# A change to a kernel

A Trainium2 kernel in raw Bass. Each change is traced through the code before it is run; then its result is given, and at the end why.

## The inputs

From the reference program:

~~~python
D_MODEL = 1024
BATCH = 1
SEQ = 256
DEPTH = 2
CHUNK = 64
HEAD_DIM = 64
N_MIX_HEADS = D_MODEL // HEAD_DIM
MEM_HEADS = 4
SELF_HEADS = N_MIX_HEADS - MEM_HEADS
SWA_KV_HEADS = 3
SWA_GROUP = SELF_HEADS // SWA_KV_HEADS
WINDOW = 128
WINDOW_CHUNKS = WINDOW // CHUNK
ROT_DIM = HEAD_DIM // 4
ROT_HALF = ROT_DIM // 2
ROPE_THETA = 500000.0
FOX_BLOCK = 128
MEM_LEN = 256
D_FF = ((8 * D_MODEL // 3 + 127) // 128) * 128
N_EXPERTS = 8
TOP_K = 2
EXPERT_BLOCK = 128
LN_EPS = 1e-5
NEG = -1e30
ATTN_SCALE = HEAD_DIM ** -0.5
DN_ALPHA = (2.0 * DEPTH) ** 0.25
DN_BETA = (8.0 * DEPTH) ** -0.25
N_SWA_LAYERS = (DEPTH + 1) // 2
N_FOX_LAYERS = DEPTH // 2
SWA_IN = (SELF_HEADS + 2 * SWA_KV_HEADS + MEM_HEADS) * HEAD_DIM
FOX_IN = (3 * SELF_HEADS + MEM_HEADS) * HEAD_DIM + SELF_HEADS
N_META = 16
ROPE_THETA_2 = 10000.0
EPS = 1e-6
A_HEADS = 4
A_DK = 128
A_DV = 128
A_CONV = 4
B_HEADS = 4
B_DH = 128
IDX_HEADS = 8
IDX_DIM = 64
TOPK_MAX = 256
TOPK_DIV = 4
Q_BLOCK = 64
def setup_inputs(seed=0):
    out = dict(first_inputs(seed))
    for name, value in second_inputs(seed + 1).items():
        if name != "x":
            out[name + "_2"] = value
    return out
def setup_inputs(seed=0):
    import zlib
    import numpy as np
    out = dict(_drawn_inputs(seed))
    spreads = {}
    factors = {'attn_sinks': 8.0,
     'a_out_norm_2': 5.472,
     'q_norm_2': 8.0,
     'k_norm_2': 8.0,
     'kidx_norm_2': 4.041,
     'norm_ffn_2': 2.687}
    for name, (base, spread) in spreads.items():
        noise = np.random.default_rng([zlib.crc32(name.encode()), seed]).standard_normal(out[name].shape)
        drawn = base * np.exp(spread * noise) if base else spread * noise
        out[name] = __import__('jax').numpy.asarray(drawn.astype(out[name].dtype))
    for name, factor in factors.items():
        out[name] = (out[name] * factor).astype(out[name].dtype)
    return out
~~~

## The kernel

This version passes the check below. Parts that the changes do not touch are left out, as marked.

~~~python
from contextlib import ExitStack, nullcontext
import numpy as np
import concourse.bass as bass
from concourse import mybir
F32 = mybir.dt.float32
F32R = mybir.dt.float32r
I32 = mybir.dt.int32
ALU = mybir.AluOpType
ACT = mybir.ActivationFunctionType
AX = mybir.AxisListType
D = 1024
KT = 8
S = 256
NM = 16
T2 = S + NM
FF = 2816
FT = FF // 128
# ... lines 18 to 20 left out
SCALE = 0.125
# ... lines 22 to 49 left out
        self.sem, self.n, self.value = sem, 0, {}
    def up(self, name=None):
        self.n += 1
        if name is not None:
            self.value[name] = (self.sem, self.n)
        return self.sem, 1
    def at(self, name):
        return self.value[name] if Steps.counted else self.value.get(name, (self.sem, 0))
    def last(self):
        return self.sem, self.n
    def same(self, name, other):
        self.value[name] = other
class Stage:
    def __init__(self, sem, name, engines="pe act dve"):
        steps = {e: Steps(sem(f"{name}_{e}")) for e in engines.split()}
        self.pe, self.act, self.dve, self.pool = (steps.get(e) for e in ("pe", "act", "dve", "pool"))
        self.all = list(steps.values())
# ... lines 67 to 75 left out
    def take(self, engine, name, *ends, keep=False):
        i = self.row.pop(0)
        assert name not in self.named, name
        self.named.add(name)
        for steps, step in self.ends[i]:
            engine.wait_ge(*steps.at(step))
        self.ends[i] = ends
        self.place[name] = i
        if not keep:
            self.row.append(i)
        return self.views[i]
    def give(self, name):
        self.row.append(self.place[name])
    def of(self, name):
        return self.views[self.place[name] if Steps.counted else self.place.get(name, 0)]
# ... lines 91 to 104 left out
    def wait_ge(self, sem, value):
        if self.seen.get(sem, 0) < value:
            self.e.wait_ge(sem, value)
            self.seen[sem] = value
# ... lines 109 to 111 left out
def build(nc, a):
    ctx = ExitStack()
    with ctx:
        def sb(name, shape, dt=F32):
            return ctx.enter_context(nc.sbuf_tensor(name, shape, dt))
        def sem(name):
            return ctx.enter_context(nc.semaphore(name))
# ... lines 119 to 124 left out
        rX = sb("rX", [128, KT * T2])
        sq_at = (nc.sbuf_base + 31) // 32 * 32
        sq = sb("sq", [128, KT * T2])
        mX_at = (nc.sbuf_base + 31) // 32 * 32
        mX = sb("mX", [128, KT, T2])
        TM = sb("TM", [128, 8, T2])
        sm = sb("sm", [128, 512])
# ... lines 132 to 134 left out
        def at(name, shape, dt, off):
            return nc.alloc_sbuf_tensor_at(name, shape, dt, offset=base + 4 * (off + NR * CH + 2 * KT * T2))
# ... lines 137 to 144 left out
        mH = at("mH", [128, KT, T2], F32R, FT * T2 + NW2 - 2 * KT * T2)
        mL = at("mL", [128, KT, T2], F32R, FT * T2 + NW2 - KT * T2)
# ... lines 147 to 161 left out
        banks = [ctx.enter_context(nc.psum_tensor(f"pb{i}", [128, 512], F32)) for i in range(8)]
        ring_sems = [sem(f"ring{i}_landed") for i in range(NR)]
        mem_landed = sem("mem_landed")
        inputs_landed = sem("inputs_landed")
        out_written = sem("out_written")
        w_high = Steps(sem("w_high_act"))
        w_low = Steps(sem("w_low_dve"))
        w_used = Steps(sem("w_used_pe"))
        mem = Stage(sem, "mem")
# ... lines 171 to 177 stand in the diff
        fox = Stage(sem, "fox")
        router = Stage(sem, "router")
        dense = Stage(sem, "dense_experts")
        moe = Stage(sem, "experts")
        joined = Steps(sem("experts_done_dve"))
        rms = Stage(sem, "rms_norm")
        pj = Stage(sem, "projections")
        sc_ = Stage(sem, "delta_scalars")
        da = Stage(sem, "delta_a", "pe act dve pool")
        db = Stage(sem, "delta_b", "pe act dve pool")
        ix = Stage(sem, "sparse_attention")
        tail = Stage(sem, "mixer_tail", "pe act dve pool")
        PB = Slots(banks)
        act_rows = Slots([TM[:, i, :] for i in range(4)])
        dve_rows = Slots([TM[:, i, :] for i in range(4)])
        turned = Slots([TM[:, i, :] for i in range(4, 6)])
        squares = Slots([TM[:, i, :] for i in range(3)])
# ... lines 195 to 200 left out
        def C(name, i=0, w=None, p=128):
            o = AT[name] + i
            return pk[0:p, o:o + (w if w is not None else dict(FIELDS)[name])]
# ... lines 204 to 216 left out
        for layer in range(2):
            for c in range(2):
                cols(a["w_mem_kv"][layer], 256 * c, 256 * c + 256)
        for layer in range(2):
# ... lines 221 to 243 left out
        for layer in range(2):
# ... lines 245 to 258 left out
            def take(self, cut):
                c = self.c
                self.c += 1
                while self.ahead <= min(c + NH - 1, self.limit - 1):
                    cut(self.ahead)
                    self.ahead += 1
                return c
# ... lines 266 to 295 left out
        qn, kn, vn = [], [], []
        for layer in range(2):
            ar = Areas(FT * T2 - (1024 if layer == 0 else 0))
            qn.append(ar.area(8 * S).rearrange("p (k t) -> p k t", k=8))
            kn.append(ar.area((3 if layer == 0 else 6) * S).rearrange("p (k t) -> p k t", t=S))
            vn.append(ar.area(2 * (192 if layer == 0 else 768)).rearrange("p (t n) -> p t n", t=2))
        cq = ar.area(24).rearrange("p (t n) -> p t n", t=2)
        R = ar.area(12 * S).rearrange("p (h t) -> p h t", t=S)
        ck = ar.area(2 * S)
# ... lines 305 to 311 stand in the diff
            heads[0].append(dict(q=qn[0][p0:p0 + 64, i // 2, :], k=kn[0][p0:p0 + 64, i // 4, :],
                                 v=[vn[0][:, t, 64 * (i // 4):64 * (i // 4) + 64] for t in range(2)],
                                 kind="swa", head=i, tile=i // 2))
            heads[1].append(dict(q=qn[1][p0:p0 + 64, i // 2, :], k=kn[1][p0:p0 + 64, i // 2, :],
                                 v=[vn[1][:, t, 64 * i:64 * i + 64] for t in range(2)],
                                 kind="fox", head=i, tile=i // 2))
        for layer in range(2):
            for i in range(4):
                p0 = 64 * (i % 2)
                heads[layer].append(dict(q=qn[layer][p0:p0 + 64, 6 + i // 2, :], k=kv_k[layer][p0:p0 + 64, i // 2, :],
                                         v=[kv_v[layer][:, t, 64 * i:64 * i + 64] for t in range(2)],
                                         kind="mem", head=i, tile=6 + i // 2))
        gs = sm[:, 312:320]
        gT = sq[0:8, 0:S]
        lo = sm[:, 200:216].rearrange("p (t n) -> p t n", t=2)
        ex = sm[:, 280:296].rearrange("p (t n) -> p t n", t=2)
        eq = sm[:, 232:248].rearrange("p (t n) -> p t n", t=2)
# ... lines 329 to 347 left out
        set_a = [four(rX[:, 512 * i:512 * i + 512]) for i in range(4)] + \
            [four(sq[:, 512 * i:512 * i + 512]) for i in range(4)] + [four(kv1[:, 0:512])]
        set_b = [four(W2[:, NW2 - 512 * (i + 1):NW2 - 512 * i]) for i in range(8)] + [four(w_extra)]
        St = four(kv1[:, 512:1024])
        sml = sm[:, 320:368].rearrange("p (t n) -> p t n", t=3)
        gb = sm[:, 368:380].rearrange("p (t n) -> p t n", t=3)
        be = sm[:, 380:392].rearrange("p (t n) -> p t n", t=3)
        sa = sm[:, 392:404].rearrange("p (t n) -> p t n", t=3)
        gc = sm[:, 404:416].rearrange("p (t n) -> p t n", t=3)
        ge = sm[:, 416:428].rearrange("p (t n) -> p t n", t=3)
        gl = sm[:, 428:440].rearrange("p (t n) -> p t n", t=3)
        gk = sm[:, 440:452].rearrange("p (t n) -> p t n", t=3)
        ea = sm[:, 452:456]
# ... lines 361 to 368 stand in the diff
        mix_of = {"a": (da, set_a), "b": (db, set_b)}
        def tensor_program(pe):
            turn = Turn()
            def mm(out, lhsT, rhs, start, stop, **kw):
                return pe.e.matmul(out, lhsT, rhs, start=start, stop=stop, **kw)
# ... lines 374 to 377 left out
            def tr(out, in_, n):
                return pe.e.transpose(out, in_, C("ident", 0, n, n))
            def take(kt, n):
                c = turn.take(lambda c: None)
                assert plan[c][1:3] == (kt, n), (c, plan[c][1:3], kt, n)
                pe.wait_ge(*w_low.at(c))
                if not plan[c][3]:
                    return c, chunk_view(small_w, c), None
                return c, chunk_view(wH[c % NH], c), chunk_view(ringL[c % NR], c)
            def product(keys, x, t0, t1, steps, name, ends, ready=None):
                c, h, l = take(KT, 128 * len(keys))
                for i, key in enumerate(keys):
                    bank = PB.take(pe, name(key), ends(key), keep=True)
                    for k in range(KT):
                        if ready is not None and i == 0:
                            pe.wait_ge(*ready(k))
                        c_ = slice(128 * i, 128 * i + 128)
# ... lines 395 to 437 left out
            def swa_projections():
                late = []
                def turn_last():
                    for key in late:
                        bank = PB.take(pe, ("swa turned", key), (swa.dve, ("turned", key)))
                        pe.wait_ge(*swa.act.at(("raw", key)))
                        mm(bank[:, 0:S], C("rot1"), act_rows.of(("swa", key))[:, 0:S], True, True).then_inc(
                            *swa.pe.up(("turned", key)))
                    late.clear()
                for n, keys in enumerate(swa_order):
                    strand = product(keys, n_, NM, T2, swa.pe, lambda key: ("swa", key),
                                     lambda key: (swa.act, ("raw", key)),
# ... lines 450 to 454 left out
                        if key not in (6, 7):
                            late.append(key)
                    run(strand)
                rows(192, n_, [A_, B_], swa.pe, lambda i: ("swa v", i), lambda i: (swa.dve, ("v", i)))
# ... lines 459 to 502 stand in the diff
                    pe.wait_ge(*res(k))
                    ins = mm(bank[:, 0:S], C("mean"), r3[:, k, NM:T2], k == 0, k == KT - 1)
                ins.then_inc(*ln.pe.up(("mu", li)))
                bank = PB.take(pe, ("var", li), (ln.act, ("sd", li)))
                for k in range(KT):
                    pe.wait_ge(*ln.act.at(("square", li, k)))
                    ins = mm(bank[:, 0:S], C("mean"), q3[:, k, NM:T2], k == 0, k == KT - 1)
                ins.then_inc(*ln.pe.up(("var", li)))
            def ffn_in(f, steps, x_low, t0, t1):
                n = t1 - t0
                for u in range(FT // 2):
                    bk = []
                    for i in range(4):
                        end = (steps.act, ("silu", f, 2 * u + i)) if i < 2 else (steps.dve, ("prod", f, 2 * u + i - 2))
                        if steps is ffn and f >= 2 and i < 2:
                            end = (steps.dve, ("conv", f, 2 * u + i))
                        bk.append(PB.take(pe, ("ffn", f, u, i, steps is dense), end))
                    for z in range(2):
                        c, h, l = take(4, 512)
                        for i, bank in enumerate(bk):
                            for k in range(4):
                                if u == 0 and i == 0 and x_low is not None:
                                    pe.wait_ge(*x_low(4 * z + k))
                                c_ = slice(128 * i, 128 * i + 128)
# ... lines 527 to 584 left out
            def dense_experts():
# ... lines 586 to 594 left out
                for e_ in range(NE):
                    ffn_in(e_, dense, None, NM, T2)
                    bk = [PB.take(pe, ("dense out", e_, i), (dense.dve, ("sum", e_, 2 * i + 1))) for i in range(4)]
                    for c in range(FT // 2):
# ... lines 599 to 601 left out
                        for g in range(KT):
                            out = bk[g // 2][:, 256 * (g % 2):256 * (g % 2) + 256]
                            for k in range(2):
                                kk = 2 * c + k
                                c_ = slice(128 * g, 128 * g + 128)
# ... lines 607 to 610 left out
            def experts():
# ... lines 612 to 617 left out
                def gather(e_):
# ... lines 619 to 637 left out
                    for t in range(2):
                        ins = mm(bank[:, 256:257], Pe[:, t, :], ex[:, t, e_:e_ + 1], t == 0, t == 1,
                                 skip_group_check=True)
# ... lines 641 to 708 left out
            def mixer(L):
# ... lines 710 to 937 left out
                def attention():
# ... lines 939 to 947 left out
                    for t in (1, 2):
                        t0, t1 = tiles[t]
                        for q_ in range(2):
# ... lines 951 to 953 left out
                            for h in range(4 * q_, 4 * q_ + 4):
                                p0 = 64 * (h % 2)
                                cc = 256 * ((h // 2) % 2)
                                ins = mm(bks[h % 2][:, cc:cc + 256], iq[p0:p0 + 64, h // 2, t0:t1],
                                         ik[p0:p0 + 64, NM:T2], (h // 2) % 2 == 0, (h // 2) % 2 == 1,
                                         skip_group_check=True)
# ... lines 960 to 975 left out
                    for i in range(n_u + 2):
# ... lines 977 to 994 left out
                        if i >= 2:
                            h, t = units[i - 2]
                            n = tiles[t][1] - tiles[t][0]
                            pt = pt2.of((L, i - 2))
# ... lines 999 to 1006 left out
                for pr in range(4):
                    c, h, l = take(KT, 256)
                    for i in range(2):
                        g = 2 * pr + i
                        for z in (1, 0):
                            bank = PB.take(pe, ("branch", L, g, z), (tail.dve, ("gated", L, g, z)))
                            pe.wait_ge(*tail.dve.at(("low", L, z)))
                            for k in range(4):
                                kk = 4 * z + k
                                c_ = slice(128 * i, 128 * i + 128)
# ... lines 1017 to 1067 left out
        def scalar_program(act):
            turn = Turn()
            def f(out, x, func, **kw):
                return act.e.activation(out, x, func, **kw)
            def copy(out, x, **kw):
                return act.e.activation(out, x, ACT.Copy, **kw)
            def high(c):
# ... lines 1075 to 1079 left out
            def take():
                turn.take(high)
            def memory():
                for k in (0, 4):
                    act.wait_ge(mem_landed, 16)
                    copy(mH[:, k:k + 4, 0:S], sq_mem[:, k:k + 4, :]).then_inc(*mem.act.up(("high", k)))
                for layer in range(2):
                    take()
                    for key in range(2):
                        act.wait_ge(*mem.pe.at(("mem k", layer, key)))
                        copy(kv_k[layer][:, key, :], PB.of(("mem k", layer, key))[:, 0:S]).then_inc(
                            *mem.act.up(("k", layer, key)))
                    take()
            def x_split():
                for k in range(KT):
                    copy(nH[:, k, NM:T2], hX[:, k, NM:T2]).then_inc(*start.act.up(k))
            def rope_table():
                act.wait_ge(*rope.dve.at("angle"))
                f(sin1, TM[:, 4, 0:S], ACT.Sin)
                f(TM[:, 3, 0:S], TM[:, 4, 0:S], ACT.Sin, scale=0.5).then_inc(*rope.act.up("sin"))
            def swa_projections():
                for keys in swa_order:
                    take()
                    for key in keys:
# ... lines 1104 to 1138 stand in the diff
                f(sm[:, 504:505], C("eps5"), ACT.Sqrt)
                for k in range(KT):
                    act.wait_ge(*ln.dve.at(("centered", li, k)))
                    f(q3[:, k, NM:T2], r3[:, k, NM:T2], ACT.Square).then_inc(*ln.act.up(("square", li, k)))
                act.wait_ge(*ln.pe.at(("var", li)))
                f(sd[:, 0:S], PB.of(("var", li))[:, 0:S], ACT.Sqrt, bias=C("eps5")).then_inc(*ln.act.up(("sd", li)))
                g, b = ("ln_attn_g", "ln_attn_b") if li % 2 == 0 else ("ln_ffn_g", "ln_ffn_b")
                for k in range(KT):
                    i = li // 2 * 8 + k
                    act.wait_ge(*ln.dve.at(("scaled", li, k)))
                    f(hX[:, k, NM:T2], r3[:, k, NM:T2], ACT.Identity, scale=C(g, i, 1), bias=C(b, i, 1)).then_inc(
                        *ln.act.up(("x", li, k)))
                    if split:
                        f(nH[:, k, NM:T2], r3[:, k, NM:T2], ACT.Identity, scale=C(g, i, 1), bias=C(b, i, 1)).then_inc(
                            *ln.act.up(("high", li, k)))
# ... lines 1154 to 1171 left out
            def conv_in(f_):
                def high_parts(u):
                    for g in range(2):
                        j = 2 * u + g
                        act.wait_ge(*ffn.dve.at(("prod", f_, j)))
                        copy(hH[:, j, :], dve_rows.of(("s", f_, j))).then_inc(*ffn.act.up(("h high", f_, j)))
# ... lines 1178 to 1189 left out
                for _ in range(2 * KT):
                    take()
            def fox_projections():
                for c in range(6):
                    take()
# ... lines 1195 to 1207 stand in the diff
                act.wait_ge(*fox.act.last())
                f(lg, lg, ACT.Exp, scale=-1.0).then_inc(*fox.act.up())
                act.wait_ge(*fox.act.last())
                f(lg, lg, ACT.Ln, bias=1.0).then_inc(*fox.act.up("ln"))
                for h in range(12):
                    act.wait_ge(*fox.pe.at(("R", h)))
                    copy(R[:, h, :], PB.of(("fox R", h))[:, 0:S]).then_inc(*fox.act.up(("R", h)))
                fox.act.same("ready", fox.act.last())
            def route():
                take()
                act.wait_ge(*router.dve.at("shifted"))
                f(ex, ex, ACT.Exp).then_inc(*router.act.up("exp"))
# ... lines 1220 to 1227 left out
            def experts():
# ... lines 1229 to 1262 left out
                def down_all(e_):
# ... lines 1264 to 1275 left out
                    for half in range(2):
                        copy(ymH[:, 512 * half:512 * half + 512], PB.of(("down", e_, half))[:, :],
                             scale=gs[:, e_ % 2:e_ % 2 + 1]).then_inc(*moe.act.up(("y", e_, half)))
# ... lines 1279 to 1298 left out
            def mixer(L):
# ... lines 1300 to 1310 left out
                def projections():
                    def pair(c, evacuate):
# ... lines 1313 to 1317 left out
                    def conv(key):
                        act.wait_ge(*pj.pe.at(("conv", L, key)))
                        copy(qkv[:, key, :], PB.of(("conv", L, key))[:, 0:T2],
                             scale=C("conv_a", (L * 12 + key) * 4 + 3, 1)).then_inc(*pj.act.up(("conv", L, key)))
                        silus()
                        late.append(key)
                    def raw(what, dst):
# ... lines 1325 to 1563 left out
        def vector_program(dve):
            turn = Turn()
            def tt(out, x, y, op):
                return dve.e.tensor_tensor(out, x, y, op)
            def ts(out, x, s1, o1):
                return dve.e.tensor_scalar(out, x, s1, None, o1)
            def ts2(out, x, s1, s2, o1, o2):
                return dve.e.tensor_scalar(out, x, s1, s2, o1, o2)
            def stt(out, x, s, y, o1, o2):
                return dve.e.scalar_tensor_tensor(out=out, in0=x, scalar=s, in1=y, op0=o1, op1=o2)
            def copy(out, x):
                return dve.e.tensor_copy(out, x)
            def recip(out, x):
                return dve.e.reciprocal(out, x)
            def rest(low, x, high):
                return tt(low, x, high.bitcast(F32), ALU.subtract)
            def low(c):
# ... lines 1581 to 1590 left out
            def take():
                turn.take(low)
# ... lines 1593 to 1629 left out
            def swa_projections():
                late = []
                def rope_last():
                    for key in late:
                        dst = qn[0][:, key, :] if key < 8 else kn[0][:, key - 8, :]
                        t2 = turned.take(dve, key)
                        dve.wait_ge(*rope.dve.at("table"))
                        dve.wait_ge(*swa.act.at(("raw", key)))
                        tt(dst, act_rows.of(("swa", key))[:, 0:S], cos1, ALU.mult)
                        dve.wait_ge(*swa.pe.at(("turned", key)))
                        tt(t2[:, 0:S], PB.of(("swa turned", key))[:, 0:S], sin1, ALU.mult).then_inc(
                            *swa.dve.up(("turned", key)))
                        dve.wait_ge(*swa.dve.last())
                        tt(dst, dst, t2[:, 0:S], ALU.add).then_inc(*swa.dve.up(("roped", key)))
# ... lines 1644 to 1649 left out
                            late.append(key)
                take()
                for i in range(2):
                    dve.wait_ge(*swa.pe.at(("swa v", i)))
                    copy(vn[0][:, i, :], PB.of(("swa v", i))[:, 0:192]).then_inc(*swa.dve.up(("v", i)))
# ... lines 1655 to 1717 stand in the diff
                        dve.wait_ge(*mixo.pe.at(("mix out", layer, key)))
                        stt(r3[:, key, NM:T2], hX[:, key, NM:T2], ALPHA, PB.of(("mix out", layer, key))[:, 0:S],
                            ALU.mult, ALU.add).then_inc(*mixo.dve.up(("res", layer, key)))
            def layer_norm(li, split=True):
                dve.wait_ge(*ln.pe.at(("mu", li)))
                mu = PB.of(("mu", li))[:, 0:S]
                for k in range(KT):
                    tt(r3[:, k, NM:T2], r3[:, k, NM:T2], mu, ALU.subtract).then_inc(*ln.dve.up(("centered", li, k)))
                dve.wait_ge(*ln.act.at(("sd", li)))
                recip(sd[:, 0:S], sd[:, 0:S]).then_inc(*ln.dve.up())
                dve.wait_ge(*ln.dve.last())
                for k in range(KT):
                    tt(r3[:, k, NM:T2], r3[:, k, NM:T2], sd[:, 0:S], ALU.mult).then_inc(*ln.dve.up(("scaled", li, k)))
                if split:
                    for k in range(KT):
                        dve.wait_ge(*ln.act.at(("high", li, k)))
                        rest(nL[:, k, NM:T2], hX[:, k, NM:T2], nH[:, k, NM:T2]).then_inc(*ln.dve.up(("low", li, k)))
# ... lines 1735 to 1823 left out
            def route():
# ... lines 1825 to 1844 left out
                src, dst = eq, cu
                for sft in (1, 2, 4):
# ... lines 1847 to 1849 left out
                    src, dst = dst, (cv if dst is cu else cu)
# ... lines 1851 to 1979 left out
            def mixer(L):
# ... lines 1981 to 2205 left out
                def attention():
# ... lines 2207 to 2218 left out
                    for t in (1, 2):
# ... lines 2220 to 2247 left out
                        if t == 1:
                            yield from col_stats(ix, "qb", 5)
                            for i in range(5):
                                dst = qb[:, i, :] if i < 4 else kb_
# ... lines 2252 to 2260 left out
                    for i in range(n_u + 2):
                        if i < n_u:
# ... lines 2263 to 2265 left out
                            bank, s2 = PB.of(("s", L, i)), st_rows[i % 6]
                            sc = sc2.take(dve, (L, i), (ix.pe, ("p T", L, i)))
# ... lines 2268 to 2352 left out
        def gpsimd_program(pool):
            def inverse(L, t, which):
# ... lines 2355 to 2358 left out
                for l in range(1, 7 if n == 128 else 4):
# ... lines 2360 to 2362 left out
                    pool.e.tensor_tensor(CT[0:n, :, 0:n], MT[0:n, :, 0:n],
                                         C("lmt", 128 * l, n, n).unsqueeze(1).to_broadcast([n, 4, n]),
                                         ALU.mult).then_inc(*st.pool.up(("C", L, t, l)))
                    for _ in range(4):
                        yield
            def delta_a(L):
                for t in (0, 1):
# ... lines 2370 to 2376 stand in the diff
                    pool.wait_ge(*tail.dve.at(("gated", L, g, 0)))
                    pool.e.tensor_tensor(gate[:, g, :], gate[:, g, :], gate[:, 8 + g, :], ALU.add).then_inc(
                        *tail.pool.up(("y", L, g)))
        def sync_program(sp):
            def chunk(c):
# ... lines 2382 to 2389 left out
            sp.e.dma_start(hX[:, :, NM:T2], a["xT"]).then_inc(inputs_landed, 16)
            sp.e.dma_start(hX[:, :, 0:NM], a["metaT"]).then_inc(inputs_landed, 16)
            for c in range(2, len(plan)):
                chunk(c)
            for k in range(KT):
                sp.wait_ge(*ffn.dve.at(("h", 3, k)))
                sp.e.dma_start(a["out"][:, k, :], hX[:, k, NM:T2]).then_inc(out_written, 16)
# ... lines 2397 to 2520 left out
    def up(w):
        lead = w.shape[:-2]
        n = len(lead)
        w = w.reshape(lead + (2, 4, 128, 2, 11, 256))
        w = w.transpose(tuple(range(n)) + (n + 4, n, n + 2, n + 1, n + 3, n + 5))
        return c(w.reshape(lead + (11, 2, 128, 4, 512)))
# ... lines 2527 to 2562 left out
~~~

## The check

Each version is built for the chip and then run in the instruction-level simulator with its race detector on. The run must end, and the outputs must be finite and agree with the reference within bounds. A version can fail by a data race, a semaphore race, a deadlock, NaN or inf, wrong values, a read of memory that it has not written, or a refusal by the build. The simulator fills memory that was never written with NaN and refuses most reads of bytes that still belong to an earlier tile.

## Change 1, to the kernel above

~~~diff
--- before.py
+++ after.py
@@ -171,7 +171,7 @@
         start = Stage(sem, "x_split", "act dve")
         rope = Stage(sem, "rope_table", "act dve")
         swa = Stage(sem, "swa")
-        att = Stage(sem, "attend")
+        att = Stage(sem, "attend", "pe act dve pool")
         mixo = Stage(sem, "mix_out")
         ln = Stage(sem, "layer_norm")
         ffn = Stage(sem, "ffn")
@@ -305,7 +305,6 @@
         lf = sm[:, 128:152].rearrange("p (t n) -> p t n", t=2)
         lg = sm[:, 152:176].rearrange("p (t n) -> p t n", t=2)
         ls = sm[:, 176:200].rearrange("p (t n) -> p t n", t=2)
-        bias_buf = [TM[:, i, 0:S] for i in range(2)]
         heads = [[], []]
         for i in range(12):
             p0 = 64 * (i % 2)
@@ -361,8 +360,12 @@
         iwt = sm[:, 456:472].rearrange("p (t n) -> p t n", t=2)
         mx8 = sm[:, 472:480]
         IS = float(8 ** -0.5 * 64 ** -0.5)
-        sc_rows = [rX[:, 512 * i:512 * i + 512] for i in range(4)]
-        pt_rows = [sq[:, 512 * i:512 * i + 512] for i in range(4)]
+        m_flat = mX[:, :, :].rearrange("p k t -> p (k t)")
+        t_flat = TM[:, :, :].rearrange("p k t -> p (k t)")
+        sc_pairs = [b[:, 1024 * i:1024 * i + 1024] for b in (rX, m_flat) for i in range(2)]
+        pt_pairs = [sq[:, 1024 * i:1024 * i + 1024] for i in range(2)]
+        bias_pairs = [t_flat[:, 1024 * i:1024 * i + 1024] for i in range(2)]
+        st_pairs = [sm[:, 16 * i:16 * i + 16] for i in range(4)]
         st_rows = [sm[:, 8 * i:8 * i + 8] for i in range(6)]
         units = [(h, t) for t in (1, 2) for h in range(4)] + [(h, 0) for h in range(4)]
         swa_order = [(0, 1), (2, 3), (4, 5), (8, 9), (10, 6), (7,)]
@@ -459,44 +462,49 @@
                 turn_last()
             def attend(layer):
                 hs = heads[layer]
-                n = len(hs)
+                n = len(hs) // 2
                 for i in range(n + 3):
                     if i < n:
-                        h = hs[i]
-                        bank = PB.take(pe, ("att qk", layer, i), (att.dve, ("scores", layer, i)))
+                        pair = hs[2 * i:2 * i + 2]
+                        end = (att.act, ("exp", layer, i)) if pair[0]["kind"] == "mem" else (att.dve, ("scores", layer, i))
+                        banks = [PB.take(pe, ("att qk", layer, i, z), end) for z in range(2)]
                         if i == 0:
                             pe.wait_ge(*(swa if layer == 0 else fox).dve.at("ready"))
                             pe.wait_ge(*(swa if layer == 0 else fox).act.at("ready"))
                         for t in range(2):
-                            ins = mm(bank[:, 256 * t:256 * t + 256], h["q"][:, 128 * t:128 * t + 128], h["k"],
-                                     t == 0, t == 1, skip_group_check=True)
-                        ins.then_inc(*att.pe.up(("qk", layer, i)))
+                            for z, h in enumerate(pair):
+                                ins = mm(banks[z][:, 256 * t:256 * t + 256], h["q"][:, 128 * t:128 * t + 128], h["k"],
+                                         t == 0, t == 1, skip_group_check=True)
+                                if t == 1:
+                                    ins.then_inc(*att.pe.up(("qk", layer, i, z)))
                     if 2 <= i <= n + 1:
                         j = i - 2
-                        bank = PB.take(pe, ("pt", layer, j), (att.act, ("pt", layer, j)))
-                        sc = sc_rows[j % 4]
-                        pe.wait_ge(*att.dve.at(("scaled", layer, j)))
-                        for kt in range(2):
-                            for t in range(2):
-                                ins = tr(bank[:, 256 * kt + 128 * t:256 * kt + 128 * t + 128],
-                                         sc[:, 256 * t + 128 * kt:256 * t + 128 * kt + 128], 128)
-                        ins.then_inc(*att.pe.up(("pt", layer, j)))
+                        for z in range(2):
+                            end = [(att.act, ("pt", layer, j))] + [(att.dve, ("pt", layer, j))] * z
+                            bank = PB.take(pe, ("pt", layer, j, z), *end)
+                            sc = sc_pairs[j % 4][:, 512 * z:512 * z + 512]
+                            pe.wait_ge(*att.pool.at(("scaled", layer, j, z)))
+                            for kt in range(2):
+                                for t in range(2):
+                                    ins = tr(bank[:, 256 * kt + 128 * t:256 * kt + 128 * t + 128],
+                                             sc[:, 256 * t + 128 * kt:256 * t + 128 * kt + 128], 128)
+                            ins.then_inc(*att.pe.up(("pt", layer, j, z)))
                     if i >= 3:
                         j = i - 3
-                        if j % 2 == 0:
-                            obank = PB.take(pe, ("att o", layer, j // 2), (att.dve, ("o", layer, j // 2)))
-                        p0 = 64 * (j % 2)
-                        pt = pt_rows[j % 4]
+                        bank = PB.take(pe, ("att o", layer, j), (att.dve, ("o low", layer, j)))
+                        pt = pt_pairs[j % 2]
                         pe.wait_ge(*att.act.at(("pt", layer, j)))
+                        pe.wait_ge(*att.dve.at(("pt", layer, j)))
                         for kt in range(2):
-                            ins = mm(obank[p0:p0 + 64, 0:S], hs[j]["v"][kt], pt[:, 256 * kt:256 * kt + 256], kt == 0,
-                                     kt == 1)
+                            for z in range(2):
+                                ins = mm(bank[64 * z:64 * z + 64, 0:S], hs[2 * j + z]["v"][kt],
+                                         pt[:, 512 * z + 256 * kt:512 * z + 256 * kt + 256], kt == 0, kt == 1)
                         ins.then_inc(*att.pe.up(("o", layer, j)))
             def mix_out(layer):
                 for c in range(4):
                     run(product([2 * c, 2 * c + 1], m_, NM, T2, mixo.pe, lambda key: ("mix out", layer, key),
                                 lambda key: (mixo.dve, ("res", layer, key)),
-                                (lambda k: mixo.dve.at(("low", layer))) if c == 0 else None))
+                                (lambda k: att.dve.at(("o low", layer, k))) if c == 0 else None))
             def layer_norm(li, res):
                 bank = PB.take(pe, ("mu", li), (ln.dve, ("centered", li, 7)))
                 for k in range(KT):
@@ -1104,35 +1112,45 @@
                         act.wait_ge(*swa.pe.at(("swa", key)))
                         src = PB.of(("swa", key))[:, 0:S]
                         if key in (6, 7):
-                            copy(qn[0][:, key, :], src).then_inc(*swa.act.up(("raw", key)))
+                            copy(qn[0][:, key, :], src, scale=SCALE).then_inc(*swa.act.up(("raw", key)))
                         else:
                             raw = act_rows.take(act, ("swa", key), (swa.dve, ("roped", key)))
                             act.wait_ge(*rope.dve.at("table"))
-                            copy(raw[:, 0:S], src).then_inc(*swa.act.up(("raw", key)))
+                            copy(raw[:, 0:S], src, scale=SCALE if key < 8 else 1.0).then_inc(*swa.act.up(("raw", key)))
                 swa.act.same("ready", swa.act.last())
                 take()
             def attend(layer):
                 hs = heads[layer]
-                n = len(hs)
+                n = len(hs) // 2
                 for i in range(n + 3):
                     if i < n:
-                        sc, s2 = sc_rows[i % 4], st_rows[i % 6]
+                        kind, sc, st = hs[2 * i]["kind"], sc_pairs[i % 4], st_pairs[i % 4]
                         act.wait_ge(*att.dve.at(("max", layer, i)))
-                        for t in range(2):
-                            ins = f(sc[:, 256 * t:256 * t + 256], sc[:, 256 * t:256 * t + 256], ACT.Exp,
-                                    bias=s2[:, t:t + 1], accum_out=s2[:, 2 + t:3 + t])
-                        if hs[i]["kind"] == "swa":
-                            ins = f(s2[:, 4:6], s2[:, 0:2], ACT.Exp, bias=C("sinks", hs[i]["head"], 1))
+                        for z in range(2):
+                            src = PB.of(("att qk", layer, i, z)) if kind == "mem" else sc[:, 512 * z:512 * z + 512]
+                            for t in range(2):
+                                ins = f(sc[:, 512 * z + 256 * t:512 * z + 256 * t + 256], src[:, 256 * t:256 * t + 256],
+                                        ACT.Exp, bias=st[:, 2 * z + t:2 * z + t + 1],
+                                        accum_out=st[:, 4 + 2 * z + t:5 + 2 * z + t])
+                        if kind == "swa":
+                            ins = f(st[:, 8:12], st[:, 8:12], ACT.Exp)
                         ins.then_inc(*att.act.up(("exp", layer, i)))
                     if 2 <= i <= n + 1:
                         j = i - 2
-                        act.wait_ge(*att.pe.at(("pt", layer, j)))
-                        if j >= 4:
-                            act.wait_ge(*att.pe.at(("o", layer, j - 4)))
-                        copy(pt_rows[j % 4], PB.of(("pt", layer, j))[:, :]).then_inc(*att.act.up(("pt", layer, j)))
+                        pt = pt_pairs[j % 2]
+                        if j >= 2:
+                            act.wait_ge(*att.pe.at(("o", layer, j - 2)))
+                        act.wait_ge(*att.pe.at(("pt", layer, j, 0)))
+                        copy(pt[:, 0:512], PB.of(("pt", layer, j, 0))[:, :])
+                        act.wait_ge(*att.pe.at(("pt", layer, j, 1)))
+                        copy(pt[:, 512:768], PB.of(("pt", layer, j, 1))[:, 0:256]).then_inc(
+                            *att.act.up(("pt", layer, j)))
+                    if i >= 3:
+                        j = i - 3
+                        act.wait_ge(*att.pe.at(("o", layer, j)))
+                        copy(mH[:, j, NM:T2], PB.of(("att o", layer, j))[:, 0:S]).then_inc(
+                            *att.act.up(("o high", layer, j)))
             def mix_out(layer):
-                act.wait_ge(*att.dve.at(("o", layer, 7)))
-                copy(mH[:, :, NM:T2], mX[:, :, NM:T2]).then_inc(*mixo.act.up(("high", layer)))
                 for c in range(4):
                     take()
             def layer_norm(li, split=True):
@@ -1195,13 +1213,15 @@
                     for key in (2 * c, 2 * c + 1):
                         dst = qn[1][:, key, :] if key < 6 else kn[1][:, key - 6, :]
                         act.wait_ge(*fox.pe.at(("fox", key)))
-                        copy(dst, PB.of(("fox", key))[:, 0:S]).then_inc(*fox.act.up(("raw", key)))
+                        copy(dst, PB.of(("fox", key))[:, 0:S], scale=SCALE if key < 6 else 1.0).then_inc(
+                            *fox.act.up(("raw", key)))
                 for c in range(3):
                     take()
                 take()
                 for key in (12, 13):
                     act.wait_ge(*fox.pe.at(("fox", key)))
-                    copy(qn[1][:, key - 6, :], PB.of(("fox", key))[:, 0:S]).then_inc(*fox.act.up(("raw", key)))
+                    copy(qn[1][:, key - 6, :], PB.of(("fox", key))[:, 0:S], scale=SCALE).then_inc(
+                        *fox.act.up(("raw", key)))
                 take()
                 act.wait_ge(*fox.dve.at(("f", 1)))
                 f(lg, lf, ACT.Abs).then_inc(*fox.act.up())
@@ -1655,63 +1675,69 @@
                 ts(sm[:, 64:76], C("sinks"), -1.0, ALU.mult).then_inc(*swa.dve.up("ready"))
             def attend(layer):
                 hs = heads[layer]
-                n = len(hs)
+                n = len(hs) // 2
+                def over_tiles(x):
+                    return x.unsqueeze(2).to_broadcast([128, 2, 2])
                 for i in range(n + 3):
                     if i < n:
-                        kind, head = hs[i]["kind"], hs[i]["head"]
-                        bank = PB.of(("att qk", layer, i))
-                        sc, s2 = sc_rows[i % 4], st_rows[i % 6]
-                        if kind == "fox":
-                            if head == 0:
+                        kind, sc, st = hs[2 * i]["kind"], sc_pairs[i % 4], st_pairs[i % 4]
+                        negmax, sink = (st[:, c:c + 4].rearrange("p (z t) -> p z t", z=2) for c in (0, 8))
+                        banks = [PB.of(("att qk", layer, i, z)) for z in range(2)]
+                        if i >= 4:
+                            dve.wait_ge(*att.pe.at(("pt", layer, i - 4, 1)))
+                        for z in range(2):
+                            dve.wait_ge(*att.pe.at(("qk", layer, i, z)))
+                            if kind == "swa":
+                                ins = tt(sc[:, 512 * z:512 * z + 512], banks[z][:, :], C("swa"), ALU.add)
+                            elif kind == "fox":
+                                head = 2 * i + z
                                 dve.wait_ge(*fox.dve.at("ready"))
-                                dve.wait_ge(*fox.act.at("ready"))
-                            for t in range(2):
-                                ins = stt(bias_buf[t], R[:, head, :], cq[:, t, head:head + 1],
-                                          C("causal", 256 * t, 256), ALU.subtract, ALU.subtract)
-                            ins.then_inc(*att.dve.up())
+                                dve.wait_ge(*att.pool.at(("bias", head)))
+                                for t in range(2):
+                                    c_ = slice(512 * z + 256 * t, 512 * z + 256 * t + 256)
+                                    ins = stt(sc[:, c_], banks[z][:, 256 * t:256 * t + 256], cq[:, t, head:head + 1],
+                                              bias_pairs[i % 2][:, c_], ALU.add, ALU.subtract)
+                            else:
+                                ins = dve.e.tensor_reduce(st[:, 2 * z:2 * z + 2],
+                                                          banks[z][:, :].rearrange("p (t k) -> p t k", t=2), AX.X,
+                                                          ALU.max, negate=True)
+                        if kind == "mem":
+                            ins.then_inc(*att.dve.up(("max", layer, i)))
+                        else:
+                            ins.then_inc(*att.dve.up(("scores", layer, i)))
                             dve.wait_ge(*att.dve.last())
-                        if i >= 4:
-                            dve.wait_ge(*att.pe.at(("pt", layer, i - 4)))
-                        dve.wait_ge(*att.pe.at(("qk", layer, i)))
-                        if kind == "fox":
-                            for t in range(2):
-                                ins = stt(sc[:, 256 * t:256 * t + 256], bank[:, 256 * t:256 * t + 256], SCALE,
-                                          bias_buf[t], ALU.mult, ALU.subtract)
-                        elif kind == "swa":
-                            ins = stt(sc, bank[:, :], SCALE, C("swa"), ALU.mult, ALU.add)
-                        else:
-                            ins = ts(sc, bank[:, :], SCALE, ALU.mult)
-                        ins.then_inc(*att.dve.up(("scores", layer, i)))
-                        dve.wait_ge(*att.dve.last())
-                        ins = dve.e.tensor_reduce(s2[:, 0:2], sc.rearrange("p (t k) -> p t k", t=2), AX.X, ALU.max,
-                                                  negate=True)
-                        if kind == "swa":
-                            ins.then_inc(*att.dve.up())
-                            dve.wait_ge(*att.dve.last())
-                            dve.wait_ge(*swa.dve.at("ready"))
-                            ins = ts(s2[:, 0:2], s2[:, 0:2], sm[:, 64 + head:65 + head], ALU.min)
-                        ins.then_inc(*att.dve.up(("max", layer, i)))
+                            ins = dve.e.tensor_reduce(st[:, 0:4], sc.rearrange("p (t k) -> p t k", t=4), AX.X, ALU.max,
+                                                      negate=True)
+                            if kind == "swa":
+                                ins.then_inc(*att.dve.up())
+                                dve.wait_ge(*att.dve.last())
+                                dve.wait_ge(*swa.dve.at("ready"))
+                                tt(negmax, negmax, over_tiles(sm[:, 64 + 2 * i:66 + 2 * i]), ALU.min).then_inc(
+                                    *att.dve.up())
+                                dve.wait_ge(*att.dve.last())
+                                ins = tt(sink, negmax, over_tiles(C("sinks", 2 * i, 2)), ALU.add)
+                            ins.then_inc(*att.dve.up(("max", layer, i)))
                     if 1 <= i <= n:
                         j = i - 1
-                        sc, s2 = sc_rows[j % 4], st_rows[j % 6]
+                        st = st_pairs[j % 4]
                         dve.wait_ge(*att.act.at(("exp", layer, j)))
-                        if hs[j]["kind"] == "swa":
-                            tt(s2[:, 2:4], s2[:, 2:4], s2[:, 4:6], ALU.add).then_inc(*att.dve.up())
+                        if hs[2 * j]["kind"] == "swa":
+                            tt(st[:, 4:8], st[:, 4:8], st[:, 8:12], ALU.add).then_inc(*att.dve.up())
                             dve.wait_ge(*att.dve.last())
-                        recip(s2[:, 2:4], s2[:, 2:4]).then_inc(*att.dve.up())
-                        dve.wait_ge(*att.dve.last())
-                        for t in range(2):
-                            ins = ts(sc[:, 256 * t:256 * t + 256], sc[:, 256 * t:256 * t + 256], s2[:, 2 + t:3 + t],
-                                     ALU.mult)
-                        ins.then_inc(*att.dve.up(("scaled", layer, j)))
-                    if i >= 3 and i % 2 == 0:
+                        recip(st[:, 4:8], st[:, 4:8]).then_inc(*att.dve.up(("inverse", layer, j)))
+                    if 2 <= i <= n + 1:
+                        j = i - 2
+                        if j >= 2:
+                            dve.wait_ge(*att.pe.at(("o", layer, j - 2)))
+                        dve.wait_ge(*att.pe.at(("pt", layer, j, 1)))
+                        copy(pt_pairs[j % 2][:, 768:1024], PB.of(("pt", layer, j, 1))[:, 256:512]).then_inc(
+                            *att.dve.up(("pt", layer, j)))
+                    if i >= 3:
                         j = i - 3
-                        dve.wait_ge(*att.pe.at(("o", layer, j)))
-                        copy(mX[:, hs[j]["tile"], NM:T2], PB.of(("att o", layer, j // 2))[:, 0:S]).then_inc(
-                            *att.dve.up(("o", layer, j // 2)))
+                        dve.wait_ge(*att.act.at(("o high", layer, j)))
+                        rest(mL[:, j, NM:T2], PB.of(("att o", layer, j))[:, 0:S], mH[:, j, NM:T2]).then_inc(
+                            *att.dve.up(("o low", layer, j)))
             def mix_out(layer):
-                dve.wait_ge(*mixo.act.at(("high", layer)))
-                rest(mL[:, :, NM:T2], mX[:, :, NM:T2], mH[:, :, NM:T2]).then_inc(*mixo.dve.up(("low", layer)))
                 for c in range(4):
                     take()
                     for key in (2 * c, 2 * c + 1):
@@ -2370,7 +2396,34 @@
                     yield from inverse(L, t, "a")
                     for _ in range(8):
                         yield
+            def attend(layer):
+                hs = heads[layer]
+                n = len(hs) // 2
+                def bias(i):
+                    if i >= 2:
+                        pool.wait_ge(*att.dve.at(("scores", layer, i - 2)))
+                    for z in range(2):
+                        pool.wait_ge(*fox.act.at(("R", 2 * i + z)))
+                        pool.e.tensor_tensor(
+                            bias_pairs[i % 2][:, 512 * z:512 * z + 512].rearrange("p (t k) -> p t k", t=2),
+                            R[:, 2 * i + z, :].unsqueeze(1).to_broadcast([128, 2, S]),
+                            C("causal").rearrange("p (t k) -> p t k", t=2), ALU.subtract).then_inc(
+                                *att.pool.up(("bias", 2 * i + z)))
+                if layer == 1:
+                    bias(0)
+                    bias(1)
+                for i in range(n):
+                    sc, st = sc_pairs[i % 4], st_pairs[i % 4]
+                    pool.wait_ge(*att.dve.at(("inverse", layer, i)))
+                    for z in range(2):
+                        c_ = sc[:, 512 * z:512 * z + 512].rearrange("p (t k) -> p t k", t=2)
+                        pool.e.tensor_tensor(c_, c_, st[:, 4 + 2 * z:6 + 2 * z].unsqueeze(2).to_broadcast([128, 2, S]),
+                                             ALU.mult).then_inc(*att.pool.up(("scaled", layer, i, z)))
+                    if layer == 1 and i + 2 < 6:
+                        bias(i + 2)
             pool.wait_ge(inputs_landed, 64)
+            attend(0)
+            attend(1)
             for L in range(2):
                 weave([delta_a(L), inverse(L, 2, "b")])
                 for g in range(KT):
~~~

### Trace

1. Hunks in order.
- `att` gains a pool semaphore.
- `bias_buf` goes. `sc_rows`/`pt_rows` become `sc_pairs` (2 in rX, 2 in mX), `pt_pairs` (sq), `bias_pairs` (TM) and `st_pairs` (sm[0:64]).
- PE `attend` runs over 8 head pairs: two qk banks, two pt banks, one o bank. `mix_out` waits per k.
- ACT scales q at projection, does exp, copies 3/4 of pt and writes mH. DVE does scores, max, inverse, the last quarter of pt and mL.
- The fox q copies gain `scale=SCALE`. Pool builds fox biases and normalises.

2. Extents. rX, mX, sq and TM each hold 8·272 = 2176 columns, and two pairs use 2048. `st_pairs[3]` ends at sm[64], where the negated sinks start. Columns 48:64 are newly used; whether left-out code keeps anything there is not shown.

3. Arithmetic, fox. Before: `qk*SCALE - ((R - cq) - causal)`. Now Pool makes `R - causal` and DVE makes `(qk + cq) - bias`, the same expression with q prescaled. Keys 0..5, 12 and 13 are q and are scaled; keys 6..11 are k and keep 1.0. Layer 0 scales key<8 and leaves 8..10. The rotation is linear, so scaling before it is harmless. No q is missed.

4. Arithmetic, swa. Max goes to st[0:4] in (z t) order; `sm[:, 64+2i:66+2i]` is broadcast over t, giving head 2i+z. Sink = negmax + sinks, exponentiated in st[8:12], then added to sums st[4:8]. For pair 5 the columns are 74:76, inside the 12 written. Each dependent DVE step has a `dve.wait_ge(*att.dve.last())`. For mem, max is taken straight from prescaled PSUM and ACT writes sc; nothing reads sc before exp. Every st column read has a writer.

5. Bank rotation. Steady takes: qk0=5i, qk1, pt0, pt1, o=5i+4 over 8 banks.
- qk_i0 reuses pt(i-4,0), freed by ACT in its trip i-2.
- qk_i1 reuses pt(i-4,1), freed by both ACT and DVE ends.
- pt(i-2,0) reuses o(i-5), freed by DVE in trip i-2.
- pt(i-2,1) and o(i-3) reuse qk(i-1,0/1), freed by scores or exp of i-1.
For i=5: pt1 needs scores(4), whose DVE trip waits only for pt(0,1), issued in PE trip 2. No take needs a later PE trip.

6. Could Pool close a cycle? Layer 1: bias(0), bias(1), then scaled(0) after inverse(0) (DVE trip 1), then bias(2), which waits scores(0). DVE trip 2 needs bias 4 and 5; available. Trip 5: bias(5) follows scaled(3), after inverse(3) in DVE trip 4. Last bias is at i=3. Pairs 6 and 7 are mem and need none. Last trips: pt stops at i=9, o(7) at i=10, matched on PE, ACT and DVE. It drains.

7. sc reuse. DVE writes sc_pairs[i%4] after `att.pe.at(("pt", layer, i - 4, 1))`; PE reached that after both scaled steps, so Pool is finished too. In the mem case ACT writes sc after max(i), behind the same wait. The accumulators st[4:8] share this chain, as Pool's reads precede scaled.

8. pt reuse. ACT and DVE both wait `("o", layer, j - 2)` before writing pt_pairs[j%2], in disjoint columns 0:768 and 768:1024. PE waits for both before o. For j=0 no local wait exists, but each waits on the pt matmul, downstream of earlier sq users. Ordered.

9. Bias reuse: Pool waits scores(i-2), the last reader. R is awaited by `fox.act.at(("R", 2 * i + z))`; causal by `inputs_landed` 64. The removed fox.act ready wait on DVE is covered through Pool. Operands are all SBUF, as GpSimd requires.

10. Bank of pt(j,1): ACT reads 0:256 and DVE reads 256:512, both released by the same PE step, with nothing between them. Is that a conflict? The Trainium skill's PSUM page says two engines on one bank and quadrant collide on silicon, reads against reads included. This is a genuine hardware hazard. As a data race it has no writer: both accesses are reads, disjoint, and the next PE take waits for both ends. Whether the race detector reports two reads is not shown.

11. The o bank interleaves two accumulation groups: z=0 on partitions 0..63, z=1 on 64..127, starts both at kt=0. No `skip_group_check`. Zero regions are per bank and 32-partition quadrant, so the second start clears nothing of the first. A group check following that rule accepts it. ACT reads the bank before DVE because `rest` waits o high. The qk pair uses distinct banks for distinct row tiles, so those do not meet.

12. Early writes to mH and mL. Formerly they came after all attention, now from trip 3. Do they overlay q, k, v or R? mH starts at 5984+NW2-4352; the layer 1 areas add up to 8728 columns. An overlap depends on NW2 and on `Areas`, both left out. Memory-phase use of mH ended before attention. No overlap can be asserted.

13. `mix_out`: PE waits o low(k) for k=0..7 in the first product, and o low follows o high, so both parts are ready; later products follow on PE. The residual write to rX follows matmuls that come after all transposes. The removed mX copy had its reader removed with it; sc now lives there.

14. Weighing. Values, slots and reuse waits all close. Remaining risks: the unordered ACT and DVE reads of pt(j,1), which a detector of bank conflicts could name as B; the early mH write; the interleaved groups. The riskiest new access is the split pt bank, closed for memory order by its two ends `[(att.act, ...)] + [(att.dve, ...)] * z`. The printed lines favour a pass, with B the main alternative.

Verdict before the run: it passes the check (chance of passing: 62 in 100).

### Result

The version failed with a data race.

~~~text
PsumBankConflict: PSUM bank conflict (core 0): Activation READ(pb5) and the earlier DVE READ(pb5) both use PSUM bank 5, partitions 0-31, and nothing orders them: the earlier instruction is DVE instruction #87 and engine Activation is only synchronized with DVE instructions through #84.
Prior Instruction I-35012 : DVE TensorCopy wait:S[attend_pe]>=8 out=[dt.float32@sq_set+768:[[2176, 128], [1, 256]]] in=[dt.float32@pb5_set+256:[[512, 128], [1, 256]]]  update:S[attend_dve]++1
Current Instruction I-1308 : ACT Activation wait:S[attend_pe]>=8 out=[dt.float32@sq_set+512:[[2176, 128], [1, 256]]] in=[dt.float32@pb5_set:[[512, 128], [1, 256]], 0, 1, 0] func=ActivationFunctionType.Copy  update:S[attend_act]++1
~~~

## Trying a fix

Step 10 found this: at `S[attend_pe]>=8`, pair 0's pt(0,1) in pb5, ACT reads 0:256 and DVE reads 256:512 (#87). ACT is synchronized only through #84. One reader must wait; DVE waiting for ACT's pt step preserves the split and adds no cycle.

~~~diff
--- before.py
+++ after.py
@@ -1731,4 +1731,5 @@
                             dve.wait_ge(*att.pe.at(("o", layer, j - 2)))
                         dve.wait_ge(*att.pe.at(("pt", layer, j, 1)))
+                        dve.wait_ge(*att.act.at(("pt", layer, j)))
                         copy(pt_pairs[j % 2][:, 768:1024], PB.of(("pt", layer, j, 1))[:, 256:512]).then_inc(
                             *att.dve.up(("pt", layer, j)))
~~~

ACT's step is attached to its last read of the bank, so DVE's read now follows it. ACT's pt work in trip i needs max(i), issued earlier in DVE's trip i, and PE steps that need no DVE pt copy of that trip, so no cycle closes. The o bank and the mem qk banks are already ordered. The early mH writes, sm columns 48:64 and the interleaved o groups ran little or not at all before the stop and may hide another fault. Chance of passing: 72 in 100.

The patched version passed the check.

The pass confirms that ordering DVE's copy after ACT's `("pt", layer, j)` cures the fault; the patched version was not run on a chip. It gives up the overlap of the two reads and keeps the three-quarter split. "One reader must wait" is too strong: ACT copying the whole z=1 bank would also do. No other place needs mending: the o bank is ordered by `("o high", layer, j)` and the mem qk banks by `("max", layer, i)`.

## Why change 1 failed

The deciding rule is in the message and in the Trainium skill's PSUM page: accesses by two different engines to one bank and 32-partition quadrant must be ordered, even reads of disjoint columns. Before the change ACT alone emptied each pt bank, with `copy(pt_rows[j % 4], ...)`, so no second reader existed.

On a chip. The same page reports the ScalarE-read with VectorE-read pair raising `PSUM_COLLISION` on trn2 when the streams overlap, mostly with wrong data. This kernel on a chip: not run.

The trace in hindsight. Step 10 went wrong in its conclusion. It had the two reads and the page that forbids them, then wrote "As a data race it has no writer". That assumed a race needs a writer, while the check reports an unordered pair of reads by two engines of one bank and quadrant as a data race. Step 14 allowed that "a detector of bank conflicts could name" the pair as B, yet favoured a pass. The two column ranges of `PB.of(("pt", layer, j, 1))`, both behind the same `att.pe` step, were enough to show the fault before the run.

Step 14 also called the bank "closed for memory order" by its two ends. Those ends only hold back the next PE user; they do not order ACT against DVE.

Step 8 names only j=0 as lacking the local reuse wait; `if j >= 2` leaves j=1 without it as well. That did not cause this failure. Step 5 says that the DVE trip of scores(4) "waits only for pt(0,1)"; it also waits for `("qk", layer, i, z)`, and earlier DVE trips wait for further PE steps. The PE steps among these come from trip 4 or earlier, so the conclusion of step 5 stands. The early mH write of step 12 and the interleaved groups of step 11 both stand in the patched version, which passed, so the check objected to neither.

To carry over. When a change lets two different engines access one PSUM bank in the same 32-partition quadrant, look for an order between the two accesses, by a direct wait or through another engine: disjoint columns, reads only, and a common wait on an earlier step do not order them.
